# A change to a kernel

A Trainium2 kernel in Tile for eight cores. Each change is traced through the code before it is run; then its result is given, and at the end why.

## The inputs

From the reference program:

~~~python
D_MODEL = 1024
BATCH = 1
SEQ = 256
DEPTH = 2
DA_HEADS = 4
DA_HEAD_DIM = 64
DA_WIDTH = DA_HEADS * 2 * DA_HEAD_DIM
MLA_HEADS = 4
MLA_Q_RANK = 256
MLA_KV_RANK = 128
MLA_NOPE_DIM = 64
MLA_ROPE_DIM = 32
MLA_V_DIM = 128
ROPE_THETA = 10000.0
AB_IN_WIDTH = 3 * DA_WIDTH + MLA_Q_RANK + MLA_KV_RANK + MLA_ROPE_DIM
AB_MIX_WIDTH = DA_WIDTH + MLA_HEADS * MLA_V_DIM
DIL_HEADS = 16
DIL_HEAD_DIM = 64
DIL_PATTERNS = ((128, 1), (512, 4), (2048, 16))
DIL_Q_BLOCK = 64
Q_BLOCK = 128
MOE_GROUPS = 4
MOE_EXPERTS_PER_GROUP = 8
MOE_EXPERTS = MOE_GROUPS * MOE_EXPERTS_PER_GROUP
MOE_TOP_K = 2
MOE_HIDDEN = 512
MOE_BLOCK = 256
N_EVEN = (DEPTH + 1) // 2
N_ODD = DEPTH // 2
DEEPNORM_ALPHA = (2 * DEPTH) ** 0.25
DEEPNORM_BETA = (8 * DEPTH) ** -0.25
NORM_EPS = 1e-5
kernel_name = 'hybrid_diff_mla_dilated_hmoe_encoder'
_drawn_inputs = setup_float32
def setup_float32(seed: int = 0) -> dict:
    key = jax.random.key(0)
    ks = iter(jax.random.split(key, 32))
    def nrm(shape, scale):
        return jax.random.normal(next(ks), shape, jnp.float32) * scale
    def gain(shape):
        return 1.0 + nrm(shape, 0.02)
    d = D_MODEL
    dil_w = DIL_HEADS * DIL_HEAD_DIM
    return {
        'x': nrm((BATCH, SEQ, d), 1.0),
        'w_in_ab': nrm((N_EVEN, d, AB_IN_WIDTH), d ** -0.5),
        'lam_q1': nrm((N_EVEN, DA_HEAD_DIM), 0.1),
        'lam_k1': nrm((N_EVEN, DA_HEAD_DIM), 0.1),
        'lam_q2': nrm((N_EVEN, DA_HEAD_DIM), 0.1),
        'lam_k2': nrm((N_EVEN, DA_HEAD_DIM), 0.1),
        'diff_norm_g': gain((N_EVEN, 2 * DA_HEAD_DIM)),
        'mla_q_norm_g': gain((N_EVEN, MLA_Q_RANK)),
        'w_uq': nrm((N_EVEN, MLA_Q_RANK, MLA_HEADS * (MLA_NOPE_DIM + MLA_ROPE_DIM)), MLA_Q_RANK ** -0.5),
        'mla_kv_norm_g': gain((N_EVEN, MLA_KV_RANK)),
        'w_ukv': nrm((N_EVEN, MLA_KV_RANK, MLA_HEADS * (MLA_NOPE_DIM + MLA_V_DIM)), MLA_KV_RANK ** -0.5),
        'w_out_ab': nrm((N_EVEN, AB_MIX_WIDTH, d), AB_MIX_WIDTH ** -0.5 * DEEPNORM_BETA),
        'w_in_c': nrm((N_ODD, d, 3 * dil_w), d ** -0.5),
        'w_out_c': nrm((N_ODD, dil_w, d), dil_w ** -0.5 * DEEPNORM_BETA),
        'ln_mix_g': gain((DEPTH, d)),
        'ln_mix_b': nrm((DEPTH, d), 0.02),
        'moe_w_group': nrm((DEPTH, d, MOE_GROUPS), d ** -0.5),
        'moe_b_group': nrm((DEPTH, MOE_GROUPS), 0.01),
        'moe_w_route': nrm((DEPTH, d, MOE_EXPERTS), d ** -0.5),
        'moe_b_route': nrm((DEPTH, MOE_EXPERTS), 0.01),
        'moe_w_gate': nrm((DEPTH, MOE_EXPERTS, d, MOE_HIDDEN), d ** -0.5),
        'moe_w_up': nrm((DEPTH, MOE_EXPERTS, d, MOE_HIDDEN), d ** -0.5),
        'moe_w_down': nrm((DEPTH, MOE_EXPERTS, MOE_HIDDEN, d), MOE_HIDDEN ** -0.5 * DEEPNORM_BETA),
        'ln_ffn_g': gain((DEPTH, d)),
        'ln_ffn_b': nrm((DEPTH, d), 0.02),
    }
def setup_float32(seed=0):
    import zlib
    import numpy as np
    out = dict(_drawn_inputs(seed))
    spreads = {}
    factors = {'lam_k2': 4.88,
     'diff_norm_g': 24.793,
     'mla_q_norm_g': 8.0,
     'mla_kv_norm_g': 8.0,
     'moe_b_group': 30.519,
     'moe_b_route': 15.868}
    for name, (base, spread) in spreads.items():
        noise = np.random.default_rng([zlib.crc32(name.encode()), seed]).standard_normal(out[name].shape)
        drawn = base * np.exp(spread * noise) if base else spread * noise
        out[name] = __import__('jax').numpy.asarray(drawn.astype(out[name].dtype))
    for name, factor in factors.items():
        out[name] = (out[name] * factor).astype(out[name].dtype)
    return out
def setup_inputs():
    return {k: jnp.asarray(v).astype(jnp.bfloat16) for k, v in setup_float32(0).items()}
~~~

## The kernel

This version passes the check below. Parts that the changes do not touch are left out, as marked.

~~~python
import contextlib
import math
import ml_dtypes
import numpy as np
import concourse.bass as bass
import concourse.tile as tile
from concourse import mybir
BF = mybir.dt.bfloat16
F32 = mybir.dt.float32
ALU = mybir.AluOpType
AF = mybir.ActivationFunctionType
AX = mybir.AxisListType
ALL = ("core_a", "core_b", "hbm")
GROUPS = [list(range(8))]
EPS = 1e-5
ALPHA = 4.0 ** 0.25
CAP = 52
NS = 4 * CAP
MORE = -(-256 // CAP) - 1
WU_S1, WU_A2A, WU_X2, WU_OC, WU_L0 = 5, 4, 4, 6, (4, 0, 0, 0)
PUMP = (7, 3, 20, 5, 6, 2, 99)
LAM_INIT = 0.8 - 0.6 * math.exp(0.0)
bf16 = ml_dtypes.bfloat16
LOOK = 3
HALVED = ((0, 1, 1, 0), (1, 0, 2, 1))
def input_shard_spec():
    return {
        "w_out_ab": (None, None, ALL),
        "w_out_c": (None, None, ALL),
    }
def _tables():
# ... lines 32 to 43 left out
    for r in range(8):
# ... lines 45 to 49 left out
        tb[r] = np.concatenate([ident, ltri, da, ii, own[:128], own[128:], np.tile(np.arange(1, CAP + 1)[None, :], (128, 1))], axis=1)
# ... lines 51 to 60 left out
    lnc = np.where(cnt > 0, np.log(np.maximum(cnt, 1)), -30000.0).astype(np.float32)
    ct = np.stack([lnc, lnc - lnc.astype(bf16).astype(np.float32), d], axis=1).astype(bf16)
    for r in range(8):
        for j in range(2):
# ... lines 65 to 68 left out
def kernel(tc, ins, outs):
    nc = tc.nc
    tabs = {k: nc.inline_tensor(v, name=f"tab_{k}") for k, v in _tables().items()}
    V, S, G, T = nc.vector, nc.scalar, nc.gpsimd, nc.tensor
# ... lines 73 to 76 left out
    with cp as cp, wp as wp, bp as bp, pp as pp:
        class _P:
            cur = None
            def tile(self, *a, **k):
                return self.cur.tile(*a, **k)
        tp = _P()
        @contextlib.contextmanager
        def scope(name):
            with tc.sbuf_pool(name=name, bufs=1, reuse_waits="tile") as p_:
                tp.cur = p_
                yield
        def ps(dt=F32):
            return pp.tile([128, 512 if dt == F32 else 1024], dt, tag="ps", name="ps")
        def b4(name, shape=None):
            return bp.tile(shape or [128, 2048], BF, tag="b4", bufs=5, name=name)
        def exchange(*pairs):
            with tc.collective(replica_groups=GROUPS, shared_outs=[p[0] for p in pairs], sems=len(pairs)) as cc:
                inc = []
                for (o, i, kw), s in zip(pairs, cc.sems):
                    inc.append(cc.remote_dma_broadcast_einops(o, i, remote_sem=s, **kw))
                for (o, i, kw), s, n in zip(pairs, cc.sems, inc):
                    cc.wait_inc(s, n, acquire=[o])
        def dep(a, b):
            tc.add_manual_dep(a.ins, b.ins.name, mybir.DependencyInfo(mybir.DependencyClass.Sync, mybir.DependencyReason.DATA), reason="pace")
        wab = ins["w_in_ab"][0].rearrange("(k p) c -> p k c", p=128)
        wml = wp.tile([128, 8, 416], BF, name="wml")
        nc.sync.dma_start(out=wml[:], in_=wab[:, :, 1536:1952])
        pid = nc.partition_id()
# ... lines 105 to 108 left out
        tabB = cp.tile([128, 704 + CAP], BF, name="tabB")
# ... lines 110 to 112 left out
        wda = wp.tile([128, 3, 8, 128], BF, tag="win", bufs=1, name="wda")
        for j in range(3):
            nc.sync.dma_start(out=wda[:, j, :, :], in_=wab[:, :, bass.ds(hd * 128 + j * 512, 128)])
        tabF = cp.tile([128, 132], F32, name="tabF")
        tabK = cp.tile([64, 256], F32, name="tabK")
# ... lines 118 to 121 left out
        wuq = wp.tile([128, 2, 96], BF, name="wuq")
        nc.scalar.dma_start(out=wuq[:], in_=ins["w_uq"][0].rearrange("(k p) c -> p k c", p=128)[:, :, bass.ds(hd * 96, 96)])
        wukv = wp.tile([128, 192], BF, name="wukv")
        nc.scalar.dma_start(out=wukv[:], in_=ins["w_ukv"][0][:, bass.ds(hd * 192, 192)])
        def pload(name, shape, dt, *srcs):
            tl = cp.tile(shape, dt, name=name)
            for sl, src in srcs:
                nc.gpsimd.dma_start(out=tl[sl] if sl is not None else tl[:], in_=src, allow_slow_non_contiguous=True)
            return tl
        lamv = cp.tile([64, 4], BF, name="lamv")
# ... lines 132 to 137 left out
        def later(out, src):
            late.append((out, src))
        lnrows = cp.tile([64, 128], BF, name="lnrows")
        go = cp.tile([128, 2], BF, name="go")
        w36 = cp.tile([128, 2, 36], BF, name="w36")
        brow = cp.tile([1, 2, 36], BF, name="brow")
        wfg = cp.tile([128, 2, 8, 4], BF, name="wfg")
        wfr = cp.tile([128, 2, 8, 32], BF, name="wfr")
        gbp = cp.tile([128, 2, 2, 8], BF, name="gbp")
        own = bass.ds(pid * 128, 128)
        later(go[:], ins["ln_mix_g"][:, own].rearrange("l c -> c l"))
        def route_params(l):
            return [
                (w36[:, l, 0:4], ins["moe_w_group"][l, own, :]),
                (w36[:, l, 4:36], ins["moe_w_route"][l, own, :]),
                (wfg[:, l], ins["moe_w_group"][l].rearrange("(p k) c -> p k c", p=128)),
                (wfr[:, l], ins["moe_w_route"][l].rearrange("(p k) c -> p k c", p=128)),
                (gbp[:, 0, l], ins["ln_mix_g"][l].rearrange("(p k) -> p k", p=128)),
                (gbp[:, 1, l], ins["ln_mix_b"][l].rearrange("(p k) -> p k", p=128)),
                (brow[:, l, 0:4], ins["moe_b_group"][l:l + 1, :]),
                (brow[:, l, 4:36], ins["moe_b_route"][l:l + 1, :]),
            ]
        for o_, s_ in route_params(0):
            later(o_, s_)
        fgb = cp.tile([128, 2, 256], BF, name="fgb")
        for j, n in enumerate(("ln_mix_g", "ln_mix_b", "ln_ffn_g", "ln_ffn_b")):
            later(lnrows[16 * j:16 * j + 16, :], ins[n].rearrange("l (k p) -> (l k) p", p=128))
        wout = [wp.tile([128, 8, 128], BF, name=f"wout{l}") for l in range(2)]
        nc.sync.dma_start(out=wout[0][:], in_=ins["w_out_ab"][0].rearrange("(k p) c -> p k c", p=128))
        xs = cp.tile([128, 2, 128], BF, name="xs")
        wg, wu, wd = {}, {}, {}
        W = wp.tile([128, 26, 4, 512], BF, name="W")
        chain = []
        def bulk(out, src, size=1.0):
            for _ in range(2 if len(late) > 5 else 1 if late else 0):
                o_, s_ = late.pop(0)
                nc.sync.dma_start(out=o_, in_=s_, allow_slow_non_contiguous=True)
            i = nc.sync.dma_start(out=out, in_=src)
            acc = 0
            for j, z in reversed(chain):
                acc += z
                if acc >= LOOK - 0.5:
                    dep(i, j)
                    break
            chain.append((i, size))
            return i
        def load_chunk(l, g, n, hf, q=0):
            d, nm_ = ((wg, "moe_w_gate"), (wu, "moe_w_up"), (wd, "moe_w_down"))[n]
            src = ins[nm_][l][bass.ds(pid + g * 8, 1), :, :].rearrange("o (k p) c -> p (o k) c", p=128)
            tl = W[:, 2 - 2 * l + 6 * g + 2 * n + hf]
            d[l, g, hf] = tl
            if g >= 2 and n == 2 and hf:
                return bulk(tl[:, :, 256 * q:256 * q + 256], src[:, :, 512 + 256 * q:768 + 256 * q], 0.5)
            if (l, g, n, hf) in HALVED:
                k0, c0 = (0, hf * 512) if n == 2 else (hf * 4, 0)
                return bulk(tl[:, 2 * q:2 * q + 2, :], src[:, k0 + 2 * q:k0 + 2 * q + 2, c0:c0 + 512], 0.5)
            return bulk(tl, src[:, :, hf * 512:(hf + 1) * 512] if n == 2 else src[:, hf * 4:(hf + 1) * 4, :])
        wc = wp.tile([128, 3, 8, 128], BF, tag="win", bufs=1, name="wc")
        wic = ins["w_in_c"][0].rearrange("(k p) c -> p k c", p=128)
        ct = cp.tile([128, 3, 384], BF, name="ct")
        sd_ = cp.tile([128, 4, 128], BF, name="sd_")
        order = [(2 * q + e, n, hf) for q in range(2) for e in range(2) for n in range(2) for hf in range(2)]
        order = [c for q in range(2) for c in order[8 * q:8 * q + 8] + [(2 * q + e, 2, hf) for hf in range(2) for e in range(2)]]
        order = [c + (0,) for c in order[:-2]] + [(g, 2, 1, q) for q in range(2) for g in (2, 3)]
        def layer(l):
            return [lambda c=c: load_chunk(l, *c) for o in order for c in ([o[:3] + (q,) for q in range(2)] if (l,) + o[:3] in HALVED else [o])]
        pend = layer(0)
        pend += [lambda j=j: bulk(wc[:, j, :, :], wic[:, :, bass.ds(pid * 128 + j * 1024, 128)]) for j in range(3)]
        pend.append(lambda: bulk(wout[1][:], ins["w_out_c"][0].rearrange("(p k) c -> p k c", p=128)))
        pend.append(lambda: bulk(ct[:], tabs["ct"][:, :].rearrange("p (a c) -> p a c", a=3)))
        pend.append(lambda: late.extend(route_params(1)))
        pend += layer(1)
        def pump(n, after=None):
            while n > 0 and pend:
                ld = pend.pop(0)()
                if ld is None:
                    continue
                n -= 1
                if after is not None:
                    dep(ld, after)
                    after = None
        pump(PUMP[0])
        ones = cp.tile([128, 128], BF, name="ones")
        V.memset(ones[:], 1.0)
        warm = cp.tile([128, 1], F32, name="warm")
        S.activation(warm[:], ones[:, 0:1], AF.Exp)
        qT = cp.tile([128, 2, 256], BF, name="qT")
        V.memset(qT[:], 0.0)
        wkx = wp.tile([128, 2, 128], BF, name="wkx")
        V.memset(wkx[:], 0.0)
        mhalf = cp.tile([128, 2], F32, name="mhalf")
        V.memset(mhalf[:], -0.5)
        c1024 = cp.tile([128, 128], BF, name="c1024")
        V.memset(c1024[:], 1.0 / 1024)
        thr = cp.tile([1, MORE], F32, name="thr")
        for j in range(MORE):
            V.memset(thr[:, j:j + 1], float((j + 1) * CAP))
        epsc = cp.tile([128, 1], F32, name="epsc")
        V.memset(epsc[:], EPS)
        def rsqrt(var):
            V.tensor_scalar(var, var, EPS, None, ALU.add)
            G.tensor_tensor(var, var, mhalf[0:var.shape[0], 0:var.shape[1]], ALU.pow)
        def warmup(n, after=None):
            p = ps()
            ms = []
            for i in range(n):
                ms.append(T.matmul(p[:], lhsT=ident, rhs=tabB[:, 0:512], start=True, stop=True))
                if i == 0 and after is not None:
                    dep(ms[0], after)
            return ms
        manual = {mybir.EngineType.SP, mybir.EngineType.PE, mybir.EngineType.Activation, mybir.EngineType.DVE}
        with scope("ta"), tc.manual_schedule(engines=manual):
            xT = b4("xT", [128, 8, 256])
            p = ps()
            for _ in range(24):
                T.matmul(p[:, 0:128], lhsT=ones[:], rhs=ones[:], start=True, stop=True)
            for t in range(2):
                for q in range(2):
                    p = ps(BF)
                    for i in range(4):
                        T.transpose(p[:, i * 128:(i + 1) * 128], xn[:, t, (4 * q + i) * 128:(4 * q + i + 1) * 128], ident)
                    (V.tensor_copy if q else S.copy)(xT[:, 4 * q:4 * q + 4, t * 128:(t + 1) * 128], p[:, 0:512].rearrange("p (a c) -> p a c", a=4))
            warmup(4)
            pkn = ps()
            rr = tp.tile([128, 4], F32, name="rr")
            junk = tp.tile([128, 128], BF, name="junk")
# ... lines 264 to 266 left out
            for t in range(2):
                S.activation(junk[:], pkn[:, t * 128:(t + 1) * 128], AF.Square, scale=128.0 ** -0.5, accum_out=rr[:, t:t + 1])
            for t in range(2):
                V.tensor_copy(xs[:, t], xn[:, bass.ds(1 - qh if t else qh, 1), bass.ds(pid * 128, 128)].rearrange("p o c -> p (o c)"))
            wkr = wp.tile([128, 8, 64], BF, name="wkr")
            V.tensor_copy(wkr[:, :, 0:32], wml[:, :, 384:416])
# ... lines 273 to 282 left out
            krf = tp.tile([64, 256], F32, name="krf")
            V.tensor_tensor(krf[:], pr_[0:64, 0:256], rk, ALU.mult)
            ckn = tp.tile([128, 2, 2, 128], BF, name="ckn")
            for t in range(2):
                V.tensor_scalar(ckn[:, 0, t, :], pkn[:, t * 128:(t + 1) * 128], rr[:, t:t + 1], None, ALU.mult)
            for t in range(2):
                V.scalar_tensor_tensor(ckn[:, 1, t, :], pkn[:, t * 128:(t + 1) * 128], rr[:, t:t + 1], ckn[:, 0, t, :], ALU.mult, ALU.subtract)
            gqf = cp.tile([128, 2], F32, name="gqf")
            V.tensor_copy(gqf[:], gq[:])
            gkvf = cp.tile([128, 1], F32, name="gkvf")
            V.tensor_copy(gkvf[:], gkv[:])
            krp = tp.tile([64, 2, 256], BF, name="krp")
            V.tensor_copy(krp[:, 0], krf[:])
            V.tensor_tensor(krp[:, 1], krf[:], krp[:, 0], ALU.subtract)
            wuqx = wp.tile([128, 2, 128], BF, name="wuqx")
# ... lines 298 to 300 left out
            wkv = tp.tile([128, 192], F32, name="wkv")
# ... lines 302 to 304 left out
            wvx = wp.tile([128, 128], BF, name="wvx")
            V.tensor_copy(wvx[:], wkv[:, 64:192])
            sqq = tp.tile([128, 256], BF, name="sqq")
            S.activation(sqq[:], pq[:, 0:256], AF.Square, scale=1.0 / 16)
            cq = tp.tile([128, 2, 2, 128], BF, name="cq")
# ... lines 310 to 322 left out
            ckT = tp.tile([128, 2, 256], BF, name="ckT")
# ... lines 324 to 327 left out
            kT = tp.tile([128, 256], BF, name="kT")
# ... lines 329 to 347 left out
            kx = tp.tile([128, 2, 256], BF, name="kx")
            S.copy(kx[:, 0], pk2[:, 0:256])
            qf = tp.tile([128, 128], F32, name="qf")
            V.tensor_tensor(qf[:], pq2[:, 0:128], rq, ALU.mult)
            qx = tp.tile([128, 2, 128], BF, name="qx")
# ... lines 353 to 357 left out
            nm = tp.tile([128, 2], F32, name="nm")
            V.tensor_reduce(nm[:], sc[:].rearrange("p (a b) -> p a b", a=2), axis=AX.X, op=ALU.max, negate=True)
            pr = tp.tile([128, 2, 256], BF, name="pr")
            sm = tp.tile([128, 2], F32, name="sm")
# ... lines 362 to 368 left out
            vA = tp.tile([128, 2, 128], BF, name="vA")
# ... lines 370 to 375 left out
            lam32 = cp.tile([64, 2], F32, name="lam32")
            lv = lamv[:].rearrange("p (a b) -> p a b", b=2)
            V.tensor_tensor(lam32[:], lv[:, :, 0], lv[:, :, 1], ALU.mult)
            lprod = cp.tile([64, 2, 2], BF, name="lprod")
# ... lines 380 to 384 left out
            le = cp.tile([128, 2], F32, name="le")
            S.activation(le[:], pl[:, 0:2], AF.Exp)
            nlam = cp.tile([128, 1], F32, name="nlam")
            V.scalar_tensor_tensor(nlam[:], le[:, 1:2], -LAM_INIT, le[:, 0:1], ALU.add, ALU.subtract)
            rs_ = tp.tile([128, 2], F32, name="rs_")
            V.reciprocal(rs_[:], sm[:])
            V.tensor_scalar(rs_[:, 1:2], rs_[:, 1:2], nlam[:, 0:1], None, ALU.mult)
            at = tp.tile([128, 256], BF, name="at")
# ... lines 393 to 395 left out
            nm2 = tp.tile([128, 1], F32, name="nm2")
            V.tensor_reduce(nm2[:], sc2[:, 0:256], axis=AX.X, op=ALU.max, negate=True)
            qsc = tp.tile([128, 1], F32, name="qsc")
            V.tensor_scalar(qsc[:], rr[:, 2:3], isq, None, ALU.mult)
            V.tensor_tensor(nm2[:], nm2[:], qsc[:], ALU.mult)
            pb = tp.tile([128, 256], BF, name="pb")
            sm2 = tp.tile([128, 1], F32, name="sm2")
            S.activation(pb[:], sc2[:, 0:256], AF.Exp, bias=nm2[:, 0:1], scale=qsc[:, 0:1], accum_out=sm2[:, 0:1])
            vB = tp.tile([128, 2, 128], BF, name="vB")
# ... lines 405 to 408 left out
            atT = tp.tile([128, 256], BF, name="atT")
            V.tensor_copy(atT[:], p[:, 0:256])
            po = ps()
            for t in range(2):
                T.matmul(po[:, 0:128], lhsT=atT[:, t * 128:(t + 1) * 128], rhs=vA[:, t, :], start=t == 0, stop=t == 1)
            S.activation(junk[:], po[:, 0:128], AF.Square, scale=128.0 ** -0.5, accum_out=rr[:, 3:4])
            rsqrt(rr[:, 3:4])
            rs2 = tp.tile([128, 1], F32, name="rs2")
            V.reciprocal(rs2[:], sm2[:])
            pbn = tp.tile([128, 256], BF, name="pbn")
# ... lines 419 to 422 left out
            pbT = tp.tile([128, 256], BF, name="pbT")
# ... lines 424 to 427 left out
            mine = tp.tile([128, 2, 128], BF, name="mine")
            S.copy(mine[:, 1, :], po2[:, 0:128])
            dgf = cp.tile([128, 1], F32, name="dgf")
            V.tensor_scalar(dgf[:], dg[:], 1.0 - LAM_INIT, None, ALU.mult)
            on = tp.tile([128, 128], BF, name="on")
            V.tensor_scalar(on[:], po[:, 0:128], rr[:, 3:4], None, ALU.mult)
            p = ps(BF)
            T.transpose(p[:, 0:128], on[:], ident)
            ev = V.tensor_scalar(mine[:, 0, :], p[:, 0:128], dgf[:, 0:1], None, ALU.mult)
            pump(PUMP[1] - 1, ev)
            oall = b4("oall", [128, 8, 256])
            exchange((oall[:], mine[:].rearrange("p a b -> p (a b)"), dict(repeat="R p f -> S p R f")))
            pump(1, warmup(8)[5])
        def outproj0(pz_, pT):
            oa = oall[:].rearrange("p (h q) (j c) -> p h q j c", q=2, j=2)
            for t in range(2):
                n = 0
                for h in range(4):
                    for j in range(2):
                        T.matmul(pz_[:, t * 128:(t + 1) * 128], lhsT=oa[:, h, t, j, :], rhs=wout[0][:, j * 4 + h, :], start=n == 0, stop=n == 7)
                        n += 1
            n = 0
            for h in range(4):
                for j in range(2):
                    T.matmul(pT[:, 0:256].rearrange("p (q c) -> p q c", q=2), lhsT=wout[0][:, j * 4 + h, :], rhs=oa[:, h, :, j, :], start=n == 0, stop=n == 7)
                    n += 1
        xsT = cp.tile([128, 256], BF, name="xsT")
        gof = cp.tile([128, 2], F32, name="gof")
        lnT = cp.tile([128, 4, 2, 8], F32, name="lnT")
        rc = cp.tile([128, 2, 2, 36], F32, name="rc")
        P = cp.tile([128, 2, NS], BF, name="P")
        Gws = cp.tile([128, 2, 4, 64], BF, name="Gws")
        hbx = [cp.tile([128, 4, 64], BF, name=f"hbx{g}") for g in range(4)]
        diag = cp.tile([128, 32], F32, name="diag")
        def early_consts():
            p = ps(BF)
            for t in range(2):
                T.transpose(p[:, t * 128:(t + 1) * 128], xs[:, t, :], ident)
            V.tensor_copy(xsT[:], p[:, 0:256])
            V.tensor_copy(gof[:], go[:])
        def late_consts(l):
            p_ = ps()
            for j in range(2):
                o = p_[:, j * 36:(j + 1) * 36]
                for w_, c0, c1 in ((wfg, 0, 4), (wfr, 4, 36)):
                    for k in range(8):
                        T.matmul(o[:, c0:c1], lhsT=gbp[:, j, l, k:k + 1].to_broadcast([128, 128]), rhs=w_[:, l, k, :], start=k == 0, stop=j == 0 and k == 7)
                    if j:
                        T.matmul(o[:, c0:c1], lhsT=ones[0:1, :], rhs=brow[:, l, c0:c1], start=False, stop=True)
            if l == 0:
                V.memset(Gws[:], 0.0)
# ... lines 479 to 487 left out
        def token_norm(pf, xo1):
            zz = tp.tile([128, 2, 2, 4, 32], BF, name="zz")
# ... lines 490 to 498 left out
            sd = tp.tile([128, 2, 32], F32, name="sd")
            mo = tp.tile([128, 2], F32, name="mo")
            for a in range(2):
                V.scalar_tensor_tensor(sd[:, a], st[:, 32 * a:32 * a + 32], 1.0, diag[:], ALU.mult, ALU.mult, accum_out=mo[:, a:a + 1])
            nv = tp.tile([128, 1], F32, name="nv")
            V.scalar_tensor_tensor(nv[:], mo[:, 0:1], mo[:, 0:1], mo[:, 1:2], ALU.mult, ALU.subtract)
            S.activation(nv[:], nv[:], AF.Sqrt, bias=epsc[:, 0:1], scale=-1.0)
            zc = tp.tile([128, 256], F32, name="zc")
            V.scalar_tensor_tensor(zc[:], zT[:, 0:256], mo[:, 0:1], fgb[:, 0, :], ALU.subtract, ALU.mult)
            V.reciprocal(nv[:], nv[:])
            x3 = tp.tile([128, 256], BF, name="x3")
            V.scalar_tensor_tensor(x3[:], zc[:], nv[:, 0:1], fgb[:, 1, :], ALU.mult, ALU.add)
            return x3
        def norm_route_moe(l, outproj, res, resT):
            pre = tp.tile([128, 256], F32, name="pre")
# ... lines 514 to 516 left out
            S1 = tp.tile([128, 2, 38], F32, name="S1")
            zb = tp.tile([128, 2, 128], BF, name="zb")
            junk = tp.tile([128, 128], BF, name="junk")
# ... lines 520 to 523 left out
            zg = tp.tile([128, 256], BF, name="zg")
            V.scalar_tensor_tensor(zg[:], pT[:, 0:256], gof[:, l:l + 1], pre[:], ALU.mult, ALU.add)
            pl_ = ps()
            for t in range(2):
                T.matmul(pl_[:, t * 36:(t + 1) * 36], lhsT=zg[:, t * 128:(t + 1) * 128], rhs=w36[:, l, :], start=True, stop=True)
            ev = V.tensor_copy(S1[:, :, 2:38], pl_[:, 0:72].rearrange("p (t c) -> p t c", t=2))
            pump(PUMP[6] if l else PUMP[2], ev)
            zall = b4("zall", [128, 8, 2, 128])
            Sa = bp.tile([128, 8, 76], F32, tag="sall", bufs=1, name="Sa")
# ... lines 533 to 535 left out
            Ss = tp.tile([128, 2, 38], F32, name="Ss")
            Sav = Sa[:].rearrange("p r (t c) -> p t c r", t=2)
            ev = V.tensor_reduce(Ss[:, :, 0:2], Sav[:, :, 0:2, :], axis=AX.X, op=ALU.add)
            if l:
                warmup(9)
            else:
                warmup(10, ev)
            nmu = tp.tile([128, 2], F32, name="nmu")
            V.tensor_scalar(nmu[:], Ss[:, :, 0], -1.0 / 1024, None, ALU.mult)
            rstd = tp.tile([128, 2], F32, name="rstd")
            V.tensor_tensor(rstd, nmu[:], nmu[:], ALU.mult)
            V.tensor_tensor(rstd, Ss[:, :, 1], rstd, ALU.subtract)
            rsqrt(rstd)
            V.tensor_reduce(Ss[:, :, 2:38], Sav[:, :, 2:38, :], axis=AX.X, op=ALU.add)
            lg = tp.tile([128, 2, 36], F32, name="lg")
            for t in range(2):
                V.scalar_tensor_tensor(lg[:, t, :], rc[:, l, 0, :], nmu[:, t:t + 1], Ss[:, t, 2:38], ALU.mult, ALU.add)
            nb = tp.tile([128, 2], F32, name="nb")
            V.tensor_tensor(nb[:], nmu[:], rstd, ALU.mult)
            for t in range(2):
                ev = V.scalar_tensor_tensor(lg[:, t, :], lg[:, t, :], rstd[:, t:t + 1], rc[:, l, 1, :], ALU.mult, ALU.add)
            if l:
                warmup(WU_S1, ev)
            xz = b4("xz", [128, 2, 8, 128])
            for hf in range(2):
                for t in range(2):
                    S.activation(xz[:, t, 4 * hf:4 * hf + 4], zall[:, 4 * hf:4 * hf + 4, t, :], AF.Identity, bias=nb[:, t:t + 1], scale=rstd[:, t:t + 1])
            gm = tp.tile([128, 2], F32, name="gm")
            V.tensor_reduce(gm[:], lg[:, :, 0:4], axis=AX.X, op=ALU.max)
            gmb = gm[:].unsqueeze(2).to_broadcast([128, 2, 4])
            pen = tp.tile([128, 2, 4], F32, name="pen")
            for t in range(2):
                V.tensor_scalar(pen[:, t, :], lg[:, t, 0:4], gm[:, t:t + 1], -1e30, ALU.is_lt, ALU.mult)
            fm = tp.tile([128, 2, 4, 8], F32, name="fm")
            V.tensor_tensor(fm[:], lg[:, :, 4:36].rearrange("p t (g j) -> p t g j", g=4), pen[:].unsqueeze(3).to_broadcast([128, 2, 4, 8]), ALU.add)
            mx = tp.tile([128, 2, 8], F32, name="mx")
            for t in range(2):
                V.max(mx[:, t, :], fm[:, t].rearrange("p g j -> p (g j)"))
            M = tp.tile([128, 2, 4], BF, name="M")
            fown = [fm[:, t, :, bass.ds(pid, 1)].rearrange("p g o -> p (g o)") for t in range(2)]
            for t in range(2):
                V.tensor_scalar(M[:, t, :], fown[t], mx[:, t, 1:2], None, ALU.is_ge)
            pc = ps()
            T.matmul(pc[:, 0:4], lhsT=ltri, rhs=M[:, 0, :], start=True, stop=True)
            T.matmul(pc[:, 4:8], lhsT=ones[:], rhs=M[:, 0, :], start=True, stop=False)
            T.matmul(pc[:, 4:8], lhsT=ltri, rhs=M[:, 1, :], start=False, stop=True)
            T.matmul(pc[:, 8:12], lhsT=ones[:], rhs=M[:, 0, :], start=True, stop=False)
            T.matmul(pc[:, 8:12], lhsT=ones[:], rhs=M[:, 1, :], start=False, stop=True)
            E = tabB[:, 640:704].rearrange("p (t c) -> p t c", t=2)
            pown = ps()
            for k in range(8):
                for t in range(2):
                    T.matmul(pown[:, k * 32:(k + 1) * 32], lhsT=zall[:, k, t, :], rhs=E[:, t, :], start=t == 0, stop=t == 1)
            ex = tp.tile([128, 2, 9], F32, name="ex")
            V.tensor_tensor(ex[:, :, 0:4], lg[:, :, 0:4], gmb, ALU.subtract)
            Q = tp.tile([128, 2, 4], BF, name="Q")
            V.scalar_tensor_tensor(Q[:].rearrange("p t g -> p (t g)"), pc[:, 0:8], 1.0, M[:].rearrange("p t g -> p (t g)"), ALU.add, ALU.mult)
            Pv = P[:].rearrange("p t (g s) -> p t g s", g=4)
            xg = bp.tile([128, 8, NS], BF, tag="xg", bufs=1, name="xg")
            def select_and_gather(q):
                for t in range(2):
                    V.tensor_tensor(Pv[:, t], iota.unsqueeze(1).to_broadcast([128, 4, CAP]), q[:, t, :].unsqueeze(2).to_broadcast([128, 4, CAP]), ALU.is_equal)
                pk = {}
                def half(k, t):
                    if t == 0:
                        pk[k] = ps()
                    T.matmul(pk[k][:, 0:NS], lhsT=xz[:, t, k, :], rhs=P[:, t, :], start=t == 0, stop=t == 1)
                    if t:
                        g_, b_ = lnT[:, 0, l, k:k + 1], lnT[:, 1, l, k:k + 1]
                        if k % 2:
                            V.tensor_scalar(xg[:, k, :], pk[k][:, 0:NS], g_, b_, ALU.mult, ALU.add)
                        else:
                            S.activation(xg[:, k, :], pk[k][:, 0:NS], AF.Identity, bias=b_, scale=g_)
                for k in range(11):
                    if k < 8:
                        half(k, 0)
                    if k >= 3:
                        half(k - 3, 1)
            select_and_gather(Q)
            sth = tp.tile([128, 2, 2, 2], BF, name="sth")
            for j, st_ in enumerate((rstd, nb)):
                V.tensor_copy(sth[:, 0, j, :], st_[:])
                V.tensor_tensor(sth[:, 1, j, :], st_[:], sth[:, 0, j, :], ALU.subtract)
            most = tp.tile([1, 1], F32, name="most")
            V.tensor_reduce(most[:], pc[0:1, 8:12], axis=AX.X, op=ALU.max)
            over = tp.tile([1, MORE], F32, name="over")
            V.tensor_tensor(over[:], most[:].to_broadcast([1, MORE]), thr[:], ALU.is_gt)
            V.tensor_reduce(most[:], over[:], axis=AX.X, op=ALU.add)
            mosti = tp.tile([1, 1], mybir.dt.int32, name="mosti")
            V.tensor_copy(mosti[:], most[:])
            V.tensor_tensor(ex[:, :, 4], mx[:, :, 1], mx[:, :, 0], ALU.subtract)
            for t in range(2):
                V.tensor_scalar(ex[:, t, 5:9], fown[t], mx[:, t, 0:1], None, ALU.subtract)
            S.activation(ex[:], ex[:], AF.Exp)
            sg = tp.tile([128, 2], F32, name="sg")
            V.tensor_reduce(sg[:], ex[:, :, 0:4], axis=AX.X, op=ALU.add)
            den = tp.tile([128, 2], F32, name="den")
            V.scalar_tensor_tensor(den[:], ex[:, :, 4], 1.0, sg[:], ALU.add, ALU.mult)
            V.reciprocal(den[:], den[:])
            gt = tp.tile([128, 2, 4], F32, name="gt")
            V.tensor_tensor(gt[:], ex[:, :, 5:9], M[:], ALU.mult)
            V.tensor_tensor(gt[:], gt[:], den[:].unsqueeze(2).to_broadcast([128, 2, 4]), ALU.mult)
            Gw = Gws
            GT = tp.tile([128, 2, 256], BF, name="GT")
            full = [128, 8, 32]
            stb = tp.tile([128, 2, 32], F32, name="stb")
            xo1 = tp.tile(full, F32, name="xo1")
            def own_stats():
                for j in range(2):
                    for n, (i, t) in enumerate(((0, 0), (0, 1), (1, 0), (1, 1))):
                        T.matmul(pown[:, 256 + 32 * j:288 + 32 * j], lhsT=sth[:, i, j, t:t + 1].to_broadcast([128, 128]), rhs=E[:, t, :], start=n == 0, stop=n == 3)
            def residual():
                V.tensor_copy(stb[:].rearrange("p a c -> p (a c)"), pown[:, 256:320])
                V.tensor_tensor(xo1[:], pown[:, 0:256].rearrange("p (k c) -> p k c", k=8), stb[:, 0].unsqueeze(1).to_broadcast(full), ALU.mult)
                V.tensor_tensor(xo1[:], xo1[:], stb[:, 1].unsqueeze(1).to_broadcast(full), ALU.add)
                V.tensor_tensor(xo1[:], xo1[:], lnT[:, 0, l, :].unsqueeze(2).to_broadcast(full), ALU.mult)
                V.tensor_tensor(xo1[:], xo1[:], lnT[:, 1, l, :].unsqueeze(2).to_broadcast(full), ALU.add)
            y = [bp.tile([128, 1024], BF, tag="y", bufs=2, name="y") for _ in range(2)]
            hbs = {}
            def gate_up(g):
# ... lines 656 to 662 left out
                else:
                    for o, w_ in ((0, wg), (4, wu)):
                        if l == 0 and g == 3 and o:
                            warmup(WU_L0[0])
                        for m in range(4):
                            for k in range(8):
                                T.matmul(p[:, (o + m) * CAP:(o + m + 1) * CAP], lhsT=w_[l, g, k // 4][:, k % 4, m * 128:(m + 1) * 128], rhs=xg[:, k, g * CAP:(g + 1) * CAP], start=k == 0, stop=k == 7)
                th = tp.tile([128, 4 * CAP], F32, name="th", bufs=2)
                S.activation(th[:], p[:, 0:4 * CAP], AF.Tanh, scale=0.5)
                V.scalar_tensor_tensor(th[:], th[:], 1.0, p[:, 0:4 * CAP], ALU.add, ALU.mult)
                hb = hbx[g]
                V.scalar_tensor_tensor(hb[:, :, 0:CAP], th[:].rearrange("p (a b) -> p a b", a=4), 0.5, p[:, 4 * CAP:8 * CAP].rearrange("p (a b) -> p a b", a=4), ALU.mult, ALU.mult)
                hbs[g] = hb
            def down(sh, n, q):
                p = ps()
                c = slice(q * 256, q * 256 + 256)
                for m in range(4):
                    for j in range(2):
                        g = 2 * sh + j
                        T.matmul(p[64 * j:64 * j + 64, 0:256], lhsT=hbs[g][:, m, :], rhs=wd[l, g, n][:, m, c], start=m == 0, stop=m == 3)
                (V.tensor_copy if q else S.copy)(y[sh][:, n * 512 + q * 256:n * 512 + q * 256 + 256], p[:, 0:256])
            def finish():
                for i in range(2):
                    p = ps()
                    for m in range(4):
                        for j in range(2):
                            T.matmul(p[64 * j:64 * j + 64, 0:128], lhsT=hbs[2 + j][:, m, :], rhs=wd[l, 2 + j, 1][:, m, 256 + 128 * i:384 + 128 * i], start=m == 0, stop=m == 3)
                    (V.tensor_copy if i else S.copy)(y[1][:, 768 + 128 * i:896 + 128 * i], p[:, 0:128])
                for i in range(2):
                    combine(1, 6 + i)
                    ev = (V.tensor_copy if i else S.copy)(part[:, :, 6 + i, :], pcs[3 + i][:, 0:256].rearrange("p (s c) -> p s c", s=8))
                return ev
            def combine(sh, k):
                one = k >= 6
                b_, c = (k - 3, 0) if one else (k // 2, k % 2)
                T.matmul(pcs[b_][:, c * 256:c * 256 + 256], lhsT=y[sh][:, k * 128:(k + 1) * 128], rhs=GT[:, sh, :],
                         start=sh == 0 and c == 0, stop=sh == 1 and (one or c == 1))
            part = b4("part", [128, 8, 8, 32])
            def weigh():
                V.tensor_tensor(Gw[:, :, :, 0:CAP], Pv, gt[:].unsqueeze(3).to_broadcast([128, 2, 4, CAP]), ALU.mult)
            def weigh_T():
                p = ps(BF)
                for sh in range(2):
                    for t in range(2):
                        T.transpose(p[:, (sh * 2 + t) * 128:(sh * 2 + t + 1) * 128], Gw[:, t, 2 * sh:2 * sh + 2, :].rearrange("p a b -> p (a b)"), ident)
                V.tensor_copy(GT[:].rearrange("p a b -> p (a b)"), p[:, 0:512])
            def combine_out(h):
                for k in (2 * h, 2 * h + 1):
                    combine(1, k)
                src = pcs[h][:].rearrange("p (k s c) -> p s k c", k=2, s=8)
                (V.tensor_copy if h == 1 else S.copy)(part[:, :, 2 * h:2 * h + 2, :], src)
            def overflow():
                with tc.If(rv > 0, preferred_fallthrough_block=True):
                    with tc.For_i(0, rv, 1, hint_engines=()):
                        V.tensor_scalar(Q[:], Q[:], -float(CAP), None, ALU.add)
                        with tc.For_i(0, 4, 1, hint_engines=()) as g:
                            one_expert(g)
            def one_expert(g):
                def w_(i, k):
                    return W[:, bass.ds(g * 6 + (2 - 2 * l + i), 1), k, :].rearrange("p o c -> p (o c)")
                two = [128, 2, CAP]
                Pd = tp.tile(two, BF, name="Pd")
                V.tensor_tensor(Pd[:], iota.unsqueeze(1).to_broadcast(two), Q[:, :, bass.ds(g, 1)].to_broadcast(two), ALU.is_equal)
                Gd = tp.tile(two, BF, name="Gd")
                V.tensor_tensor(Gd[:], Pd[:], gt[:, :, bass.ds(g, 1)].to_broadcast(two), ALU.mult)
                p = ps()
                for k in range(8):
                    for t in range(2):
                        T.matmul(p[:, k * CAP:(k + 1) * CAP], lhsT=xz[:, t, k, :], rhs=Pd[:, t, :], start=t == 0, stop=t == 1)
                ov = bp.tile([128, 2, 512], F32, tag="b4", bufs=5, name="ov")
# ... lines 733 to 742 left out
                hd_ = tp.tile([CAP, 512], BF, name="hd_")
# ... lines 744 to 747 left out
                hT = tp.tile([128, 4, CAP], BF, name="hT")
                V.tensor_copy(hT[:].rearrange("p a b -> p (a b)"), p[:, 0:4 * CAP])
                yd = tp.tile([CAP, 1024], BF, name="yd")
# ... lines 751 to 758 left out
                gT = tp.tile([CAP, 256], BF, name="gT")
                V.tensor_copy(gT[:], p[0:CAP, 0:256])
                for h in range(4):
# ... lines 762 to 764 left out
                    dst = part[:, :, 2 * h:2 * h + 2, :].rearrange("p s a c -> p a s c")
                    V.tensor_tensor(dst, dst, p[:].rearrange("p (a s c) -> p a s c", a=2, s=8), ALU.add)
            gate_up(0)
            gate_up(1)
            weigh()
            gate_up(2)
            for n in range(2):
                for q in range(2):
                    down(0, n, q)
            weigh_T()
            own_stats()
            gate_up(3)
            residual()
            pcs = [ps() for _ in range(5)]
            for k in range(8):
                combine(0, k)
            if l == 0:
                warmup(WU_L0[1])
            down(1, 0, 0)
            down(1, 0, 1)
            combine_out(0)
            if l == 0:
                warmup(WU_L0[2])
            down(1, 1, 0)
            combine_out(1)
            combine_out(2)
            if l == 0:
                warmup(WU_L0[3])
            ev = finish()
            warmup(WU_A2A)
            rv = nc.values_load(mosti[0:1, 0:1], min_val=0, max_val=MORE)
            overflow()
            if l == 0:
                for i, n in enumerate(("ln_ffn_g", "ln_ffn_b")):
                    dep(nc.sync.dma_start(out=fgb[:, i, :], in_=ins[n][1].rearrange("(j c) -> j c", j=4).unsqueeze(1).to_broadcast([4, 32, 256])), ev)
                pump(PUMP[3], ev)
            warmup(WU_A2A)
            S.activation(warm[:], ones[:, 0:1], AF.Sqrt)
            recv = b4("recv", [128, 8, 256])
            exchange((recv[:], part[:].rearrange("p s k c -> p s (k c)"), dict(rearrange="R p S f -> S p R f")))
# ... lines 805 to 809 left out
            z2 = tp.tile([128, 8, 32], F32, name="z2")
            V.scalar_tensor_tensor(z2[:], xo1[:], ALPHA, pf[:, 0:256].rearrange("p (k c) -> p k c", k=8), ALU.mult, ALU.add)
            zz = tp.tile([128, 2, 8, 32], BF, name="zz")
            S.activation(zz[:, 1], z2[:], AF.Square)
            V.tensor_copy(zz[:, 0], z2[:])
            pst = ps()
            for k in range(8):
                T.matmul(pst[:, 0:64].rearrange("p (a c) -> p a c", a=2), lhsT=ones[:], rhs=zz[:, :, k, :], start=k == 0, stop=k == 7)
            st = tp.tile([128, 2, 32], F32, name="st")
            V.tensor_scalar(st[:].rearrange("p a c -> p (a c)"), pst[:, 0:64], 1.0 / 1024, None, ALU.mult)
            r2 = tp.tile([128, 32], F32, name="r2")
            V.tensor_tensor(r2[:], st[:, 0, :], st[:, 0, :], ALU.mult)
            V.tensor_tensor(r2[:], st[:, 1, :], r2[:], ALU.subtract)
            S.activation(r2[:], r2[:], AF.Sqrt, bias=epsc[:, 0:1])
            S.activation(warm[:], ones[:, 0:1], AF.Exp)
            V.tensor_tensor(z2[:], z2[:], st[:, 0, :].unsqueeze(1).to_broadcast(full), ALU.subtract)
            V.tensor_tensor(z2[:], z2[:], lnT[:, 2, l, :].unsqueeze(2).to_broadcast(full), ALU.mult)
            V.reciprocal(r2[:], r2[:])
            V.tensor_tensor(z2[:], z2[:], r2[:].unsqueeze(1).to_broadcast(full), ALU.mult)
            x2 = tp.tile([128, 8, 32], BF, name="x2")
            ev = V.tensor_tensor(x2[:], z2[:], lnT[:, 3, l, :].unsqueeze(2).to_broadcast(full), ALU.add)
            if l == 0:
                pump(PUMP[4], ev)
            return x2
        with scope("tm0"), tc.manual_schedule(engines=manual):
# ... lines 835 to 838 left out
        with scope("tc"), tc.manual_schedule(engines=manual):
            xk = [xTc[:, k].rearrange("p r c -> p (r c)") for k in range(8)]
            x2T = cp.tile([128, 256], BF, name="x2T")
            kTc = tp.tile([128, 256], BF, name="kTc")
            scs = [[ps()[:, 0:256] for _ in range(2)] for _ in range(2)]
            for h in range(2):
                for qt in range(2):
                    o = scs[h][qt]
                    cs = slice(128 * (1 - qt), 128 * (1 - qt) + 256)
                    for n, (w_, c_) in enumerate(((ident, 0), (ident, 1), (sd_[:, 2 * h], 2), (sd_[:, 2 * h + 1], 2))):
                        T.matmul(o, lhsT=w_, rhs=ct[:, c_, cs], start=n == 0, stop=False)
            warmup(WU_X2)
            for j in range(2):
                p = ps()
                for k in range(8):
                    T.matmul(p[:, 0:256], lhsT=wc[:, j, k, :], rhs=xk[k], start=k == 0, stop=k == 7)
                if j == 0:
                    for h in range(2):
# ... lines 857 to 863 left out
            vC = tp.tile([128, 2, 128], BF, name="vC")
# ... lines 865 to 867 left out
            nmc = tp.tile([128, 2, 2], F32, name="nmc")
            smc = tp.tile([128, 2, 2], F32, name="smc")
            pc_ = tp.tile([128, 2, 2, 256], BF, name="pc_")
            pcT = tp.tile([128, 2, 2, 256], BF, name="pcT")
# ... lines 872 to 890 left out
            oT = tp.tile([128, 256], BF, name="oT")
# ... lines 892 to 895 left out
            x2n = cp.tile([128, 2, 128], BF, name="x2n")
# ... lines 897 to 901 left out
        def outproj1(pz_, pT):
            for t in range(2):
                for k in range(8):
                    m = T.matmul(pz_[:, t * 128:(t + 1) * 128], lhsT=oc[:, k, t * 128:(t + 1) * 128], rhs=wout[1][:, k, :], start=k == 0, stop=k == 7)
                    if t + k == 0:
                        pump(1, m)
            for k in range(8):
                T.matmul(pT[:, 0:256], lhsT=wout[1][:, k, :], rhs=oc[:, k, :], start=k == 0, stop=k == 7)
        with scope("tm1"), tc.manual_schedule(engines=manual):
            x3 = norm_route_moe(1, outproj1, x2n, x2T[:])
            fin = bp.tile([128, 8, 256], BF, tag="fin", bufs=1, name="fin")
# ... lines 913 to 916 left out
~~~

## The check

Each version is built for the chip and then run in the instruction-level simulator with its race detector on. The run must end, and the outputs must be finite and agree with the reference within bounds. A version can fail by a data race, a semaphore race, a deadlock, NaN or inf, wrong values, a read of memory that it has not written, or a refusal by the build. The simulator fills memory that was never written with NaN and refuses most reads of bytes that still belong to an earlier tile. Tile gives a tile its slot at its first write; tiles of one tag take their slots in the order in which the code first writes them, while other ready work may be reordered; a deadlock over slots is found when the kernel is built. The race detector takes semaphore waits and drains, with what follows from them, as order. Queue order serves between TensorE's matmuls and transposes, except in the row-tile case below; on another engine it does not order a compute instruction's write after an earlier compute instruction's read, whatever the distance. It also counts as data races, when nothing orders them, two engines on one PSUM bank and 32-partition quadrant, reads included; two matmuls from different row tiles of one tiling mode into one bank and quadrant; and two Pool instructions in which different Q7 cores both read or both write the same 16 partitions, the cores being counted from each operand's start partition. A wait on an engine's compute instruction covers its earlier compute instructions. Most reads of SBUF or PSUM bytes last written under another tensor's name are refused, padding included.

## Change 1, to the kernel above

~~~diff
--- before.py
+++ after.py
@@ -17,12 +17,12 @@
 CAP = 52
 NS = 4 * CAP
 MORE = -(-256 // CAP) - 1
-WU_S1, WU_A2A, WU_X2, WU_OC, WU_L0 = 5, 4, 4, 6, (4, 0, 0, 0)
-PUMP = (7, 3, 20, 5, 6, 2, 99)
+WU_S1, WU_A2A, WU_X2, WU_OC, WU_L0 = 5, 4, 4, 6, (0, 0, 0, 0)
+PUMP = (7, 3, 20, 5, 7, 2, 99)
 LAM_INIT = 0.8 - 0.6 * math.exp(0.0)
 bf16 = ml_dtypes.bfloat16
 LOOK = 3
-HALVED = ((0, 1, 1, 0), (1, 0, 2, 1))
+HALVED = ((0, 1, 2, 0), (1, 1, 2, 0), (1, 1, 2, 1))
 def input_shard_spec():
     return {
         "w_out_ab": (None, None, ALL),
@@ -202,9 +202,11 @@
         def layer(l):
             return [lambda c=c: load_chunk(l, *c) for o in order for c in ([o[:3] + (q,) for q in range(2)] if (l,) + o[:3] in HALVED else [o])]
         pend = layer(0)
-        pend += [lambda j=j: bulk(wc[:, j, :, :], wic[:, :, bass.ds(pid * 128 + j * 1024, 128)]) for j in range(3)]
+        wcs = [lambda j=j: bulk(wc[:, j, :, :], wic[:, :, bass.ds(pid * 128 + j * 1024, 128)]) for j in range(3)]
+        pend += wcs[:2]
+        pend.append(lambda: bulk(ct[:], tabs["ct"][:, :].rearrange("p (a c) -> p a c", a=3)))
+        pend.append(wcs[2])
         pend.append(lambda: bulk(wout[1][:], ins["w_out_c"][0].rearrange("(p k) c -> p k c", p=128)))
-        pend.append(lambda: bulk(ct[:], tabs["ct"][:, :].rearrange("p (a c) -> p a c", a=3)))
         pend.append(lambda: late.extend(route_params(1)))
         pend += layer(1)
         def pump(n, after=None):
@@ -249,7 +251,7 @@
         with scope("ta"), tc.manual_schedule(engines=manual):
             xT = b4("xT", [128, 8, 256])
             p = ps()
-            for _ in range(24):
+            for _ in range(60):
                 T.matmul(p[:, 0:128], lhsT=ones[:], rhs=ones[:], start=True, stop=True)
             for t in range(2):
                 for q in range(2):
@@ -434,10 +436,10 @@
             p = ps(BF)
             T.transpose(p[:, 0:128], on[:], ident)
             ev = V.tensor_scalar(mine[:, 0, :], p[:, 0:128], dgf[:, 0:1], None, ALU.mult)
-            pump(PUMP[1] - 1, ev)
+            pump(PUMP[1] - 2, ev)
             oall = b4("oall", [128, 8, 256])
             exchange((oall[:], mine[:].rearrange("p a b -> p (a b)"), dict(repeat="R p f -> S p R f")))
-            pump(1, warmup(8)[5])
+            pump(2, warmup(8)[5])
         def outproj0(pz_, pT):
             oa = oall[:].rearrange("p (h q) (j c) -> p h q j c", q=2, j=2)
             for t in range(2):
@@ -564,25 +566,23 @@
             V.tensor_reduce(gm[:], lg[:, :, 0:4], axis=AX.X, op=ALU.max)
             gmb = gm[:].unsqueeze(2).to_broadcast([128, 2, 4])
             pen = tp.tile([128, 2, 4], F32, name="pen")
-            for t in range(2):
-                V.tensor_scalar(pen[:, t, :], lg[:, t, 0:4], gm[:, t:t + 1], -1e30, ALU.is_lt, ALU.mult)
+            V.tensor_tensor(pen[:], lg[:, :, 0:4], gmb, ALU.is_lt)
             fm = tp.tile([128, 2, 4, 8], F32, name="fm")
-            V.tensor_tensor(fm[:], lg[:, :, 4:36].rearrange("p t (g j) -> p t g j", g=4), pen[:].unsqueeze(3).to_broadcast([128, 2, 4, 8]), ALU.add)
+            V.scalar_tensor_tensor(fm[:], pen[:].unsqueeze(3).to_broadcast([128, 2, 4, 8]), -1e30, lg[:, :, 4:36].rearrange("p t (g j) -> p t g j", g=4), ALU.mult, ALU.add)
             mx = tp.tile([128, 2, 8], F32, name="mx")
             for t in range(2):
                 V.max(mx[:, t, :], fm[:, t].rearrange("p g j -> p (g j)"))
             M = tp.tile([128, 2, 4], BF, name="M")
-            fown = [fm[:, t, :, bass.ds(pid, 1)].rearrange("p g o -> p (g o)") for t in range(2)]
-            for t in range(2):
-                V.tensor_scalar(M[:, t, :], fown[t], mx[:, t, 1:2], None, ALU.is_ge)
-            pc = ps()
+            fown = fm[:, :, :, bass.ds(pid, 1)].rearrange("p t g o -> p t (g o)")
+            V.tensor_tensor(M[:], fown, mx[:, :, 1:2].to_broadcast([128, 2, 4]), ALU.is_ge)
+            pown = ps()
+            pc = pown[:, 448:460]
             T.matmul(pc[:, 0:4], lhsT=ltri, rhs=M[:, 0, :], start=True, stop=True)
             T.matmul(pc[:, 4:8], lhsT=ones[:], rhs=M[:, 0, :], start=True, stop=False)
             T.matmul(pc[:, 4:8], lhsT=ltri, rhs=M[:, 1, :], start=False, stop=True)
             T.matmul(pc[:, 8:12], lhsT=ones[:], rhs=M[:, 0, :], start=True, stop=False)
             T.matmul(pc[:, 8:12], lhsT=ones[:], rhs=M[:, 1, :], start=False, stop=True)
             E = tabB[:, 640:704].rearrange("p (t c) -> p t c", t=2)
-            pown = ps()
             for k in range(8):
                 for t in range(2):
                     T.matmul(pown[:, k * 32:(k + 1) * 32], lhsT=zall[:, k, t, :], rhs=E[:, t, :], start=t == 0, stop=t == 1)
@@ -606,11 +606,11 @@
                             V.tensor_scalar(xg[:, k, :], pk[k][:, 0:NS], g_, b_, ALU.mult, ALU.add)
                         else:
                             S.activation(xg[:, k, :], pk[k][:, 0:NS], AF.Identity, bias=b_, scale=g_)
-                for k in range(11):
+                for k in range(12):
                     if k < 8:
                         half(k, 0)
-                    if k >= 3:
-                        half(k - 3, 1)
+                    if k >= 4:
+                        half(k - 4, 1)
             select_and_gather(Q)
             sth = tp.tile([128, 2, 2, 2], BF, name="sth")
             for j, st_ in enumerate((rstd, nb)):
@@ -624,8 +624,7 @@
             mosti = tp.tile([1, 1], mybir.dt.int32, name="mosti")
             V.tensor_copy(mosti[:], most[:])
             V.tensor_tensor(ex[:, :, 4], mx[:, :, 1], mx[:, :, 0], ALU.subtract)
-            for t in range(2):
-                V.tensor_scalar(ex[:, t, 5:9], fown[t], mx[:, t, 0:1], None, ALU.subtract)
+            V.tensor_tensor(ex[:, :, 5:9], fown, mx[:, :, 0:1].to_broadcast([128, 2, 4]), ALU.subtract)
             S.activation(ex[:], ex[:], AF.Exp)
             sg = tp.tile([128, 2], F32, name="sg")
             V.tensor_reduce(sg[:], ex[:, :, 0:4], axis=AX.X, op=ALU.add)
@@ -688,6 +687,7 @@
                         for j in range(2):
                             T.matmul(p[64 * j:64 * j + 64, 0:128], lhsT=hbs[2 + j][:, m, :], rhs=wd[l, 2 + j, 1][:, m, 256 + 128 * i:384 + 128 * i], start=m == 0, stop=m == 3)
                     (V.tensor_copy if i else S.copy)(y[1][:, 768 + 128 * i:896 + 128 * i], p[:, 0:128])
+                combine_out(2)
                 for i in range(2):
                     combine(1, 6 + i)
                     ev = (V.tensor_copy if i else S.copy)(part[:, :, 6 + i, :], pcs[3 + i][:, 0:256].rearrange("p (s c) -> p s c", s=8))
@@ -778,18 +778,11 @@
             pcs = [ps() for _ in range(5)]
             for k in range(8):
                 combine(0, k)
-            if l == 0:
-                warmup(WU_L0[1])
             down(1, 0, 0)
             down(1, 0, 1)
+            down(1, 1, 0)
             combine_out(0)
-            if l == 0:
-                warmup(WU_L0[2])
-            down(1, 1, 0)
             combine_out(1)
-            combine_out(2)
-            if l == 0:
-                warmup(WU_L0[3])
             ev = finish()
             warmup(WU_A2A)
             rv = nc.values_load(mosti[0:1, 0:1], min_val=0, max_val=MORE)
@@ -814,9 +807,8 @@
             V.tensor_copy(zz[:, 0], z2[:])
             pst = ps()
             for k in range(8):
-                T.matmul(pst[:, 0:64].rearrange("p (a c) -> p a c", a=2), lhsT=ones[:], rhs=zz[:, :, k, :], start=k == 0, stop=k == 7)
-            st = tp.tile([128, 2, 32], F32, name="st")
-            V.tensor_scalar(st[:].rearrange("p a c -> p (a c)"), pst[:, 0:64], 1.0 / 1024, None, ALU.mult)
+                T.matmul(pst[:, 0:64].rearrange("p (a c) -> p a c", a=2), lhsT=c1024[:], rhs=zz[:, :, k, :], start=k == 0, stop=k == 7)
+            st = pst[:, 0:64].rearrange("p (a c) -> p a c", a=2)
             r2 = tp.tile([128, 32], F32, name="r2")
             V.tensor_tensor(r2[:], st[:, 0, :], st[:, 0, :], ALU.mult)
             V.tensor_tensor(r2[:], st[:, 1, :], r2[:], ALU.subtract)
~~~

### Trace

1. Hunks in order.
- Constants: `WU_L0` becomes all zeros, `PUMP[4]` goes 6 to 7, `HALVED` names three other chunks.
- `pend`: `ct` moves between `wcs[1]` and `wcs[2]`, ahead of `wout[1]`.
- Opening matmuls go from 24 to 60 in one `ps` bank.
- Attention tail: one bulk load moves from before the exchange to after it.
- Routing: `pen`, `M` and `ex[:, :, 5:9]` become whole-tile Vector ops, and `fm` becomes a `scalar_tensor_tensor`. `pc` becomes columns 448:460 of `pown`.
- Gather: the lag goes from 3 to 4.
- Tail: `combine_out(2)` moves into `finish`, and `down(1, 1, 0)` moves ahead of `combine_out(0)`.
- Final norm: weights `c1024`, with `st` now a view of `pst` in PSUM.

2. Do the halved chunks cover their tiles? For (0,1,2,0), g is 1, so the `g >= 2` branch is skipped; `k0, c0 = (0, 0)`. q=0 loads rows 0:2 and q=1 rows 2:4 of all 512 columns. (1,1,2,0) does likewise, and (1,1,2,1) uses c0 = 512. The dropped names take the whole-chunk return. Every tile is filled.

3. Can a layer-1 load be emitted before a layer-0 read of the same `W` slot? `order` has 24 - 2 + 4 = 26 entries. Layer 0 has one halved chunk, giving 27 loads, the old count. Next come wc0, wc1, ct (30), wc2 (31), wout1 (32), then layer 1. Pumps total 7, then 1 and 2 (10), then 20 (30). `PUMP[3]` reaches 35 only after `overflow()`, so layer-1 chunks enter after all layer-0 readers in program order, and Tile's tracking orders the bytes. All layer-0 weights are emitted by load 27, before `gate_up(0)`.

4. Are `wc[2]`, `wout[1]` and `ct` issued before use? They are loads 31, 32 and 30; scope `tc` comes after `PUMP[3]`. `late.extend(route_params(1))` adds eight entries: load 33 leaves 6, load 34 leaves 4, load 35 leaves 3, and the seven loads of `PUMP[4]` drain the rest. Layer 1 now has 28 loads, and `PUMP[6] = 99` takes any remainder before the layer-1 experts.

5. Around the first exchange, `pump(1, ev)` and `pump(2, warmup(8)[5])` still total three. `late` prints 13 entries, with lines 132 to 137 partly unseen. After seven bulk loads they fall 11, 9, 7, 5, 4, 3, 2; loads 8 and 9 empty the list. The helper definitions and `tm0` come later. The added DMA wait is on a warmup matmul that needs only `ident`, `tabB` and a bank, so no cycle forms.

6. Routing values. `pen` is now 0 or 1, and `fm = pen * -1e30 + lg` equals the old sum. `fown` is [128,2,4], t stepping 32 and g stepping 8; `mx[:, :, 1:2].to_broadcast` has the same shape. `M` and `ex` receive what the per-t loops gave.

7. Does `scalar_tensor_tensor` accept the `fm` operands? They print three free dimensions. `pen` has t and g contiguous, so it reduces to (8 at step 1, 8 at step 0). `lg` reduces to (2 at step 36, 32 at step 1), and `fm` to one run of 64. The Trainium skill does not state this instruction's pattern limit. Each stream alone needs at most two dimensions, a count that printed uses such as the `hb` write already have. A small build risk remains.

8. Does sharing `pown` break accumulation? The skill's PSUM page says a first matmul clears the written bits of the whole bank on the 32-partition quadrants it writes, not its data. The order is: cols 448:452 single; 452:456 start then add; 456:460 start then add; then eight pairs at k*32. Each pair closes before another `start=True`. `own_stats` later runs two four-matmul groups in 256:320, one after the other. No open group is cleared, and no columns overlap.

9. Can Vector read `pc` while TensorE writes that bank? `Q` and `most` are coded after the `pown` matmuls, and `own_stats` after both reads. Tile's bank tracker orders two engines within one tensor's bank, so the reads wait for the pairs and `own_stats` waits for the reads. `Q` needs only `M` and these matmuls, so there is no circle. Every column read was written.

10. Bank pressure in the gather: at k=4, pk[0] to pk[4] are live when `half(0, 1)` runs, plus `pown`: six banks. Before, four pk tiles plus `pc` and `pown` were also six. The last trip, k=11, does `half(7, 1)`, so all eight are evacuated.

11. Tail order. Combines for k=0 to 3 read `y[1]` columns 0:512, written by the first two `down(1, ...)` calls. `combine_out(2)` reads 512:768, written by `down(1, 1, 0)`. `finish` writes 768:1024 before combines 6 and 7. Five `pcs` banks plus three `down` banks fill eight. The two `finish` banks come from down tiles whose copies stand ahead of the `combine_out` copies on Scalar and Vector and depend only on completed down matmuls. `pown` is freed by `residual()`, coded earlier. No slot cycle appears, and `ev` remains the last copy.

12. Final norm: 1/1024 is exact in bf16, so `pst` holds the means directly. Is `V.tensor_tensor(r2[:], st[:, 0, :], st[:, 0, :], ALU.mult)` legal? Both tensor inputs are now PSUM. The skill's PSUM page allows VectorE one and says a second is read as zeros, with no error reported. This is a genuine violation on the chip. Then `r2` would be 0 instead of mean².

13. What would that cost? `r2 = st[:, 1, :] - r2` would be E[z²] rather than E[z²] - mean². `z2` is sqrt(2)*1 times a layer-normed value plus expert output, averaged over 1024 features. Gains are near 1 and biases near 0.02, so the mean should be a few hundredths, mean² about 1e-3, beside a variance near 2 or more. The scale shifts by a few parts in ten thousand, below a bf16 step. If the simulator multiplies the true values, nothing changes. Only a builder check would make it fatal, and the cited text names none.

14. Other reads of `st`: `st[:, 1, :]` minus SBUF `r2`, and SBUF `z2` minus a broadcast of `st[:, 0]`, each have one PSUM input. `ones` is replaced by `c1024`, memset at the start under its own name. `pst` stays live until the z2 subtraction, with few other banks in use.

15. Weighing: loads, slots, bank sharing and tail order all close. The riskiest new access is the double PSUM read in `r2`. Its numeric effect is closed by step 13, leaving a build refusal there, or over the `fm` operands, as the main alternative. The forecast is a pass with moderate confidence.

Verdict before the run: it passes the check (chance of passing: 60 in 100).

### Result

The version was refused by the build.

~~~text
AssertionError: tensor_tensor: in0 and in1 cannot both be in PSUM; an instruction reads at most one non-scalar input from PSUM (copy one to SBUF first)
~~~

## Trying a fix

Step 12 found it: with `st` a view of `pst`, `in0` and `in1` of the `r2` product are both the PSUM slice `st[:, 0, :]`, which the build refuses. The repair can put one factor in SBUF; `r2` can hold it, so the view and `c1024` stay.

~~~diff
--- before.py
+++ after.py
@@ -811,5 +811,6 @@
             st = pst[:, 0:64].rearrange("p (a c) -> p a c", a=2)
             r2 = tp.tile([128, 32], F32, name="r2")
-            V.tensor_tensor(r2[:], st[:, 0, :], st[:, 0, :], ALU.mult)
+            V.tensor_copy(r2[:], st[:, 0, :])
+            V.tensor_tensor(r2[:], r2[:], st[:, 0, :], ALU.mult)
             V.tensor_tensor(r2[:], st[:, 1, :], r2[:], ALU.subtract)
             S.activation(r2[:], r2[:], AF.Sqrt, bias=epsc[:, 0:1])
~~~

The copy and the product each read one PSUM tensor, and the product yields mean² in fp32. The later subtractions already pair one PSUM view with SBUF. No tile or bank is added, and the in-place write uses the same elements as its input. What remains is a fault that the refusal hid, in the eight-bank tail or the shared `pown` bank; both were counted as closing, so a pass is likely. Chance of passing: 85 in 100.

The patched version passed the check.

The run confirms that the build accepts both new Vector lines and that the values, slots and races pass; the patched version was not run on a chip. The patch cures the fault with one short copy into `r2`. It gives up no part of the change: `c1024` and the PSUM view `st` stay. No other printed place needs mending. The other hunks passed only together, so none is proven alone.

## Why change 1 failed

The rule that decides the case is in the Trainium skill's PSUM page: one VectorE instruction takes at most one tensor input from PSUM. Before the change, `st = tp.tile([128, 2, 32], F32, name="st")`, filled by a `V.tensor_scalar`, gave the squaring line its own SBUF copy of the statistics. The line itself was untouched; what protected it was the tile that the change deleted.

On a chip. The build refuses this version, so no program exists and nothing reaches a chip.

The trace in hindsight. Step 12 reached the line and the rule, and called it "a genuine violation on the chip". Step 13 then went wrong: it weighed only how far a zeroed mean² would shift `r2`, and set the build aside because "the cited text names none". Step 15 rested on that numeric estimate, kept a build refusal only as the main alternative, and still forecast a pass.

The check as printed fails a version for "a refusal by the build". The page states the limit as a rule of the instruction. The size of the numeric error has no bearing on whether a builder accepts the operands, so an illegal operand found in step 12 should have decided the forecast.

Step 7's possible refusal over the `fm` operands did not come about: the patched version keeps that line and passes. The load counts of steps 3 to 5, the bank count of step 10 and the tail order of step 11 hold on a recount of the printed lines; the left-out lines, such as 132 to 137, were not counted.

To carry over. When a change replaces an SBUF copy by a view of a PSUM tile, go through every later reader of that name and count its PSUM tensor inputs: a `tensor_tensor` that squares the view has two, and that is a build refusal however small the numeric effect would be.
